# A change to a kernel

A Trainium2 kernel in raw Bass. Each change is traced through the code before it is run; then its result is given, and at the end why.

## The inputs

From the reference program:

~~~python
D_MODEL = 1024
BATCH = 1
SEQ = 256
DEPTH = 2
CHUNK = 64
N_MIXERS = 2
RMS_EPS = 1e-6
SWA_WINDOW = 128
SWA_CHUNKS = SWA_WINDOW // CHUNK
A_HEADS = 16
A_KV_HEADS = 4
A_GROUP = A_HEADS // A_KV_HEADS
A_HEAD_DIM = 64
A_Q_DIM = A_HEADS * A_HEAD_DIM
A_KV_DIM = A_KV_HEADS * A_HEAD_DIM
A_QKV_DIM = A_Q_DIM + 2 * A_KV_DIM
B_QK_HEADS = 8
B_V_HEADS = 16
B_HEAD_DIM = 128
B_QK_DIM = B_QK_HEADS * B_HEAD_DIM
B_V_DIM = B_V_HEADS * B_HEAD_DIM
B_CONV_DIM = 2 * B_QK_DIM + B_V_DIM
B_IN_DIM = B_CONV_DIM + B_V_DIM + 2 * B_V_HEADS
CONV_WIDTH = 4
D_FF_DENSE = 2816
N_EXPERTS = 8
TOP_K = 2
D_FF_EXPERT = 3584
kernel_name = 'hybrid_swa_sink_gdn_moe_trunk'
_drawn_inputs = setup_inputs
def setup_inputs(seed: int = 0) -> dict:
    key = jax.random.key(seed)
    ks = jax.random.split(key, 24)
    n_a = (DEPTH + 1) // 2
    n_b = DEPTH // 2
    f32 = jnp.float32
    def w(k, shape, fan_in):
        return jax.random.normal(k, shape, f32) * (fan_in ** -0.5)
    dt = jnp.exp(jax.random.uniform(ks[9], (n_b, B_V_HEADS), f32, np.log(1e-3), np.log(1e-1)))
    return {
        'x': jax.random.normal(ks[0], (BATCH, SEQ, D_MODEL), f32),
        'norm_g': 1.0 + 0.02 * jax.random.normal(ks[1], (DEPTH, 2, D_MODEL), f32),
        'final_norm_g': 1.0 + 0.02 * jax.random.normal(ks[2], (D_MODEL,), f32),
        'attn_w_qkv': w(ks[3], (n_a, D_MODEL, A_QKV_DIM), D_MODEL),
        'attn_b_qkv': 0.02 * jax.random.normal(ks[4], (n_a, A_QKV_DIM), f32),
        'attn_sinks': 0.5 * jax.random.normal(ks[5], (n_a, A_HEADS), f32),
        'attn_w_o': w(ks[6], (n_a, A_Q_DIM, D_MODEL), A_Q_DIM),
        'dn_w_in': w(ks[7], (n_b, D_MODEL, B_IN_DIM), D_MODEL),
        'dn_conv_w': w(ks[8], (n_b, CONV_WIDTH, B_CONV_DIM), CONV_WIDTH),
        'dn_a_log': jnp.log(jax.random.uniform(ks[10], (n_b, B_V_HEADS), f32, 1.0, 16.0)),
        'dn_dt_bias': dt + jnp.log(-jnp.expm1(-dt)),
        'dn_norm_g': 1.0 + 0.02 * jax.random.normal(ks[11], (n_b, B_HEAD_DIM), f32),
        'dn_w_o': w(ks[12], (n_b, B_V_DIM, D_MODEL), B_V_DIM),
        'ffn_w_gate': w(ks[13], (n_a, D_MODEL, D_FF_DENSE), D_MODEL),
        'ffn_w_up': w(ks[14], (n_a, D_MODEL, D_FF_DENSE), D_MODEL),
        'ffn_w_down': w(ks[15], (n_a, D_FF_DENSE, D_MODEL), D_FF_DENSE),
        'moe_w_router': w(ks[16], (n_b, D_MODEL, N_EXPERTS), D_MODEL),
        'moe_w_gate': w(ks[17], (n_b, N_EXPERTS, D_MODEL, D_FF_EXPERT), D_MODEL),
        'moe_w_up': w(ks[18], (n_b, N_EXPERTS, D_MODEL, D_FF_EXPERT), D_MODEL),
        'moe_w_down': w(ks[19], (n_b, N_EXPERTS, D_FF_EXPERT, D_MODEL), D_FF_EXPERT),
    }
def setup_inputs(seed=0):
    import zlib
    import numpy as np
    out = dict(_drawn_inputs(seed))
    spreads = {}
    factors = {}
    for name, (base, spread) in spreads.items():
        noise = np.random.default_rng([zlib.crc32(name.encode()), seed]).standard_normal(out[name].shape)
        drawn = base * np.exp(spread * noise) if base else spread * noise
        out[name] = jnp.asarray(drawn.astype(out[name].dtype))
    for name, factor in factors.items():
        out[name] = (out[name] * factor).astype(out[name].dtype)
    return out
~~~

## The kernel

This version passes the check below. Parts that the changes do not touch are left out, as marked.

~~~python
from contextlib import ExitStack
import numpy as np
import concourse.bass as bass
from concourse import mybir
ALU = mybir.AluOpType
ACT = mybir.ActivationFunctionType
F32 = mybir.dt.float32
F32R = mybir.dt.float32r
I32 = mybir.dt.int32
U32 = mybir.dt.uint32
AX_X = mybir.AxisListType.X
P = 128
SEQ = 256
TB = SEQ // P
D = 1024
# ... lines 16 to 32 left out
TILE, TILES = 32, 3
SLOTS = TILE * TILES
# ... lines 35 to 41 left out
def table():
# ... lines 43 to 52 left out
    parts["iota32"] = j % TILE + 0 * i
    parts["dump"] = np.where(j < TILES, 4 * (2 * SEQ + TILE * j + i % TILE), 0) + i // TILE
    at, out = 0, []
# ... lines 56 to 67 left out
def trunk(nc, x, norm_g, final_norm_g, w_qkv, b_qkv, sinks, w_o, w_in, conv_w, a_log, dt_bias, dn_norm_g,
          dn_w_o, f_gate, f_up, f_down, w_router, e_gate, e_up, e_down, tab, ali, out):
    sems = {}
    psum = nc.alloc_psum_tensor("banks", [P, 8 * 512], F32)
    bank = [psum[:, n * 512:(n + 1) * 512] for n in range(8)]
    products = psum[:, 0:TILES * 512].rearrange("p (t c) -> p t c", t=TILES)
    base = (nc.sbuf_base + 63) // 64 * 64
    KB = 1024
    def at(name, n, kb, dt=F32, parts=P):
# ... lines 77 to 83 left out
    X = at("X", TB * D, 112)[:, :].rearrange("p (b d) -> p b d", b=TB)
    tabs = at("tabs", 10 * P, 120)
    par = at("par", 964, 128)
    S = at("S", GH * BH, 131.875)[:, :].rearrange("p (h d) -> p h d", h=GH)
# ... lines 88 to 132 left out
    next_rows = at("next_rows", 2 * TILES, W0 + 30.25, I32)
    gather_rows = next_rows[:, TILES:2 * TILES]
    scatter_rows = at("scatter_rows", TILES, W0 + 30.3125, I32)
    dest = at("dest", TB * TURNS, W0 + 30.5)[:, :].rearrange("p (b e) -> p b e", b=TB)
    tilerow = at("tilerow", TB * TURNS * 2 * TILES, W0 + 30.75)[:, :].rearrange("p (b e t) -> p b e t", b=TB, t=2 * TILES)
# ... lines 138 to 142 left out
    xg = xg_rows[:, :].rearrange("p (t k s) -> p t k s", t=TILES, k=KT)
    ylast = at("ylast", TILES * 256, W0 + 26)
    yrow = at("yrow", TILES * 256, W0 + 33)
    zeros = at("zeros", D, W0 + 0)
    chosen = at("chosen", 2 * TB * D, W0 + 0)[:, :].rearrange("p (k b d) -> p k b d", k=2, b=TB)
    esil = at("esil", TILES * 512, W0 + 36)[:, :].rearrange("p (t c) -> p t c", t=TILES)
    ehid = at("ehid", TILES * 256, W0 + 57)
    ehT = [at(f"ehT{n}", TILES * 256, W0 + 60 + 3 * n) for n in range(2)]
    selr = at("selr", TB * TILES * P, W0 + 54)[:, :].rearrange("p (b t s) -> p b t s", b=TB, t=TILES)
    selTr = at("selTr", TB * TILES * P, W0 + 66)
    late = at("late", 2 * P, W0 + 70)
    iota32, dump = late[:, 0:P], late[:, P:P + 2 * TILES]
# ... lines 155 to 177 left out
    cmb = small(TB)
# ... lines 179 to 183 left out
    own, earlier = ranks[:, 0:3 * NE], ranks[:, 3 * NE:6 * NE]
# ... lines 185 to 192 left out
    with ExitStack() as ctx:
        def sem(name):
            if name not in sems:
                sems[name] = ctx.enter_context(nc.semaphore(name))
            return sems[name]
# ... lines 198 to 278 left out
        LAST_BANKS = (6, 7, 0, 1, 2, 3, 4, 5)
# ... lines 280 to 299 left out
        def _(sp):
            x_rows = x[0].rearrange("(b p) d -> p b d", p=P)
            sp.dma_start(ident, tab[:, 0:P]).then_inc(ident_loaded, 16)
            sp.dma_start(X[:, :, 0:D // 2], x_rows[:, :, 0:D // 2]).then_inc(x_loaded, 16)
            sp.dma_start(grow[:, :], norm_g.rearrange("l n (k p) -> (l n k) p", p=P)).then_inc(sem("rows_loaded"), 16)
            sp.dma_start(cwrow[:, :], conv_w[0].rearrange("w (t c) -> (w t) c", c=P)).then_inc(sem("rows_loaded"), 16)
            sp.dma_start(X[:, :, D // 2:], x_rows[:, :, D // 2:]).then_inc(x_late, 16)
# ... lines 307 to 394 left out
        def _(pool):
# ... lines 396 to 471 left out
            def body(it, last):
# ... lines 473 to 476 left out
                for t in range(TILES):
# ... lines 478 to 480 left out
                if not last:
# ... lines 482 to 484 left out
                    for t in range(TILES):
# ... lines 486 to 499 left out
        def _(act):
# ... lines 501 to 521 left out
            def sum_squares():
                for b in range(TB):
                    i = act.activation(squares[:, b, :], X[:, b, :], ACT.Square, accum_out=ms[:, b:b + 1])
# ... lines 525 to 640 left out
            for g in range(GROUPS):
# ... lines 642 to 680 left out
                for lv in range(1, LEVELS):
                    u = g * (LEVELS - 1) + lv - 1
                    if lv < LEVELS - 1:
                        for q in range(2):
                            act.wait_ge(*((sem("TT_ready"), 4 * (u - 1) + 2 * q + 2) if lv > 1 else (sem("TT0_ready"), 2 * g + 2)))
                            for b in range(TB):
                                n_ = slice(4 * b + 2 * q, 4 * b + 2 * q + 2)
# ... lines 688 to 693 left out
                    if more and lv == 1:
                        projected(g + 1, 1)
                    ahead(2 + lv)
                act.wait_ge(sem("wT_psum"), g + 1)
                for b in range(TB):
                    i = act.copy(wT[:, 4 * b:4 * b + 4, :], four(4 + b))
                i.then_inc(sem("wT_ready"), 1)
                for b in range(TB):
                    act.wait_ge(sem("v_psum"), g * TB + b + 1)
                    act.copy(vnew, bank[2].rearrange("p (h d) -> p h d", h=GH)).then_inc(sem("v_ready"), 1)
                    act.wait_ge(sem("o_psum"), g * TB + b + 1)
                    for h in range(GH):
                        i = act.activation(osq[:, h * P:(h + 1) * P], bank[b][:, h * P:(h + 1) * P], ACT.Square,
                                           accum_out=ss8[:, 4 * b + h:4 * b + h + 1])
                    i.then_inc(sem("sq_ready"), 1)
                    if b == 0:
                        ahead(9)
            outputs_hi(GROUPS - 1)
            hi_panels.upto(P_MOE - 1)
            for j in range(4):
                act.wait_ge(sem("hT_psum"), 13 + j)
                act.copy(hTf[:, 2 * j:2 * j + 2, :], bank[j].rearrange("p (k t) -> p k t", k=2)).then_inc(sem("hTf_ready"), 1)
            for b in range(TB):
                act.wait_ge(sem("h2_ready"), b + 1)
                act.copy(h2hi[:, b, :], H3[:, b, :]).then_inc(sem("h2hi_ready"), 1)
            def silu(used, wide_):
                n_ = 512 if wide_ else 256
                act.wait_ge(panel_used, used)
                act.activation(esil[64:P, :, 0:n_], products[0:64, :, 0:n_], ACT.Silu).then_inc(sem("esil_ready"), 1)
            def picked_rows(done):
                for h in range(2):
                    act.wait_ge(sem("pick_psum"), done + (h + 1))
                    act.copy(picked[:, h * 512:(h + 1) * 512], bank[6 + h]).then_inc(sem("picked_ready"), 1)
            def gathered_sb():
                for h in range(2):
                    act.wait_ge(sem("gath_psum"), h + 1)
                    rows_ = bank[6 + h].rearrange("p (k s) -> p k s", k=4)[:, :, 0:SLOTS]
                    act.copy(xg[:, :, 4 * h:4 * h + 4, :].rearrange("p t k i -> p k t i"),
                             rows_.rearrange("p k (t i) -> p k t i", t=TILES)).then_inc(sem("xg_ready"), 1)
            def output_row(used, dst, name):
                act.wait_ge(panel_used, used)
                act.copy(dst[:, 0:512], bank[4])
                act.copy(dst[:, 512:768], bank[5][:, 0:256]).then_inc(sem(name), 1)
            def body(it, last):
                def used(i):
                    return it * EP + (B_MOE + i)
                output_row(used(0), yrow, "yrow_ready")
                silu(used(G1 + 8), True)
                if last:
                    act.wait_ge(sem("selT_psum"), 1)
                    act.copy(selTr[:, 0:512], bank[6])
                    act.copy(selTr[:, 512:768], bank[7][:, 0:256]).then_inc(sem("selT_ready"), 1)
                silu(used(G2 + 8), True)
                silu(used(G3 + 4), False)
                if last:
                    return
                silu(used(GN + 8), True)
            act.wait_ge(sem("route_dve"), 1)
            act.activation(e2[:, 0:2], e2[:, 0:2], ACT.Exp).then_inc(sem("route_act"), 1)
            picked_rows(0)
            gathered_sb()
            silu(P_MOE + 8, True)
            act.wait_ge(sem("npass_ready"), 1)
            final = last_turn(act)
            with act.Fori(0, final) as it:
# ... lines 759 to 765 stand in the diff
            chain = [0]
            def link(i):
                chain[0] += 1
                i.then_inc(sem("dve_chain"), 1)
                dve.wait_ge(sem("dve_chain"), chain[0])
            def lo(n, v):
                if v == 0:
                    h_ = slice(0, PANEL // 2)
                    dve.wait_ge(sem("first_half_hi"), 1)
                    dve.tensor_tensor(wlo[:, h_], raw[:, h_], whi[:, h_].bitcast(F32), ALU.subtract)\
                        .then_inc(sem("first_half_lo"), 1)
                    h_ = slice(PANEL // 2, PANEL)
                    dve.wait_ge(hi_ready, 1)
                    dve.tensor_tensor(wlo[:, h_], raw[:, h_], whi[:, h_].bitcast(F32), ALU.subtract).then_inc(lo_ready, 1)
                    return
                dve.wait_ge(hi_ready, v + 1)
                dve.tensor_tensor(slot(wlo, n, SPLIT), slot(raw, n, RAW), slot(whi, n, SPLIT).bitcast(F32),
                                  ALU.subtract).then_inc(lo_ready, 1)
            lo_panels = Split(lo)
            def split_lo(norm):
                for j in range(4):
                    dve.wait_ge(sem("xhi_ready"), 4 * norm + j + 1)
                    for k in range(2 * j, 2 * j + 2):
                        s_ = slice(k * SEQ, (k + 1) * SEQ)
                        i = dve.scalar_tensor_tensor(out=xlo[:, s_], in0=bank[j][:, k % 2 * SEQ:(k % 2 + 1) * SEQ],
                                                     scalar=gcol[:, norm * KT + k:norm * KT + k + 1],
                                                     in1=xhi[:, s_].bitcast(F32), op0=ALU.mult, op1=ALU.subtract)
                    i.then_inc(sem("xlo_ready"), 1)
            def add_y(used, nth):
                for h in range(2):
                    dve.wait_ge(*((panel_used, used) if h else (sem("half_rows"), nth)))
                    for b in range(TB):
                        s_ = X[:, b, h * 512:(h + 1) * 512]
                        i = dve.tensor_tensor(s_, s_, bank[4 + 2 * b + h], ALU.add)
                    i.then_inc(sem("x_ready"), 1)
            dve.memset(spare[:, :].bitcast(F32), 0.0).then_inc(sem("spare_ready"), 1)
            dve.memset(sa[:, 0:1], 0.0).then_inc(sem("warm_ready"), 1)
            dve.memset(kT[:, :, 0:CHUNK], 0.0)
            dve.memset(vsh[0:HD, 0, :], 0.0).then_inc(sem("pads_ready"), 1)
            dve.wait_ge(sem("rows_psum"), 1)
            dve.tensor_copy(convw, bank[4][:, 4 * KT:4 * KT + P])
            dve.tensor_copy(gcol, bank[4][:, 0:4 * KT]).then_inc(sem("gcol_ready"), 1)
            dve.wait_ge(sem("gcol_ready"), 1)
            split_lo(0)
            for c in range(3):
                lo_panels.upto(min(2 * c + 3, P_WO))
                dve.wait_ge(panel_used, 2 * c + 2)
                dve.wait_ge(sem("rs_ready"), 1)
                dve.wait_ge(bias_loaded, 48)
                for b in range(TB):
                    s_ = slice(QKV_COLS[c], QKV_COLS[c] + 512)
                    i = dve.scalar_tensor_tensor(out=qkv[:, b, s_], in0=bank[4 + 2 * (c % 2) + b],
                                                 scalar=rs[:, b:b + 1], in1=bqkv[:, s_], op0=ALU.mult, op1=ALU.add)
                i.then_inc(sem("qkv_ready"), 1)
            for f in (7, 9):
                dve.wait_ge(sem("head_psum"), f + 1)
                dve.tensor_copy(head_dst(f), head_src(f)).then_inc(sem("head_sb_late"), 1)
            dve.wait_ge(bias_loaded, 48)
            sk2 = sink16.rearrange("p (j r) -> p r j", r=2)
            for r in range(2):
                i = dve.tensor_copy(sink8[r * HD:(r + 1) * HD, :], sk2[r * HD:(r + 1) * HD, r, :])
            link(i)
            def largest(n):
                dve.wait_ge(sem("score_psum"), n + 1)
                for h in range(2):
# ... lines 831 to 874 left out
            for c in range(FCH + 1):
                if c < FCH:
# ... lines 877 to 879 left out
                    for b in range(TB):
                        s_ = slice(b * 256, b * 256 + 256)
# ... lines 882 to 930 left out
            def outputs_lo(g):
                for f in range(2):
                    dve.wait_ge(sem("onhi_ready"), 2 * g + f + 1)
                    s_ = slice(f * 512, (f + 1) * 512)
                    dve.tensor_tensor(onlo[:, s_], bank[f], onhi[:, s_].bitcast(F32), ALU.subtract).then_inc(sem("onlo_ready"), 1)
            def add_outputs(g, h, first_bank):
                dve.wait_ge(panel_used, WO[g, h] + 1)
                for b in range(TB):
                    s_ = X[:, b, h * 512:(h + 1) * 512]
# ... lines 940 to 954 left out
            for g in range(GROUPS):
# ... lines 956 to 988 left out
                def shared(b, m):
                    kk = bank[2 + b].rearrange("p (k m f) -> p k m f", k=2, m=2)[:, :, m, :]
                    return kk.unsqueeze(2).broadcast_to([P, 2, 2, P])
                def by_pairs(t, b):
                    return t[:, 4 * b:4 * b + 4, :].rearrange("p (k r) f -> p k r f", r=2)
                for b in range(TB):
                    i = dve.tensor_tensor(by_pairs(A, b), shared(b, 1), by_pairs(EB, b), ALU.mult)
                i.then_inc(sem("A_ready"), 1)
                dve.wait_ge(sem("A_ready"), g + 1)
                level0 = tb_("level0").unsqueeze(1).broadcast_to([P, GH, P])
                eye = ident.unsqueeze(1).broadcast_to([P, GH, P])
                for b in range(TB):
                    dve.tensor_tensor(T[:, 4 * b:4 * b + 4, :], A[:, 4 * b:4 * b + 4, :], level0, ALU.mult)\
                        .then_inc(sem("T0_ready"), 1)
                dve.wait_ge(sem("masked"), g + 1)
                for b in range(TB):
                    i = dve.tensor_tensor(by_pairs(attnT, b), shared(b, 0), by_pairs(E, b), ALU.mult)
                i.then_inc(sem("attn_ready"), 1)
                dve.wait_ge(sem("attn_ready"), g + 1)
                for b in range(TB):
                    dve.wait_ge(sem("TT0_psum"), 2 * g + b + 1)
                    dve.tensor_tensor(TT[:, 4 * b:4 * b + 4, :], eye, bank[b].rearrange("p (n f) -> p n f", n=4), ALU.subtract)\
                        .then_inc(sem("TT0_ready"), 1)
                ahead(2)
                for lv in range(1, LEVELS):
                    u = g * (LEVELS - 1) + lv - 1
                    for q in range(2):
                        dve.wait_ge(sem("P_psum"), 2 * u + q + 1)
                        p_ = bank[2 + q][:, 0:128].rearrange("p (h f) -> p h f", h=2)
                        if lv < LEVELS - 1:
                            same = tb_(f"level{lv}")[:, 0:64].unsqueeze(1).broadcast_to([P, 2, 64])
                            i = dve.tensor_tensor(Pc[:, 2 * q:2 * q + 2, :], p_, same, ALU.mult)
                        else:
                            i = dve.tensor_copy(Pc[:, 2 * q:2 * q + 2, :], p_)
                        i.then_inc(sem("P_ready"), 1)
                    if lv == 1:
                        dve.wait_ge(sem("TT0_ready"), 2 * g + 2)
                    for q in range(2):
                        dve.wait_ge(sem("dTT_psum"), 2 * u + q + 1)
                        for b in range(TB):
                            d_ = of_blocks(bank[2 + 2 * b + q][:, 0:128].rearrange("p (h f) -> p h f", h=2), lv, None)
                            t_ = of_blocks(TT[:, 4 * b + 2 * q:4 * b + 2 * q + 2, :], lv, 1)
                            dve.tensor_tensor(t_, t_, d_, ALU.subtract).then_inc(sem("TT_ready"), 1)
                    if g and lv == 3:
                        add_outputs(g - 1, 1, lambda b, h: 6 + b).then_inc(sem("outputs_added"), 1)
                    ahead(2 + lv)
                for b in range(TB):
                    if b == 0:
                        dve.wait_ge(sem("s_psum"), g + 1)
                        dve.tensor_copy(S, bank[3].rearrange("p (h d) -> p h d", h=GH)).then_inc(sem("S_ready"), 1)
                    elif g + 1 < GROUPS:
                        z_scaled(g + 1)
                    dve.wait_ge(sem("rs_ready"), 3 + 3 * g + 2 + b)
                    o3 = otmp[b][:, :].rearrange("p (h d) -> p h d", h=GH)
                    link(dve.tensor_tensor(o3, bank[b].rearrange("p (h d) -> p h d", h=GH),
                                           r8[:, 4 * b:4 * b + 4].unsqueeze(2).broadcast_to([P, GH, BH]), ALU.mult))
                    z_ = group_part(g)[:, b, :]
                    dve.wait_ge(sem("zg_ready"), g + 1)
                    dve.tensor_tensor(z_, z_, otmp[b][:, :], ALU.mult).then_inc(sem("o_done"), 1)
                    if b == 0:
                        ahead(9)
            outputs_lo(GROUPS - 1)
            lo_panels.upto(P_MOE - 1)
            for h in range(2):
                add_outputs(GROUPS - 1, h, lambda b, h: 4 + 2 * b + h).then_inc(sem("x_ready"), 1)
            dve.wait_ge(sem("x_ready"), 6)
# ... lines 1055 to 1063 stand in the diff
                dve.scalar_tensor_tensor(out=H3[:, b, :], in0=X[:, b, :], scalar=rs[:, b:b + 1], in1=gain3[:, :],
                                         op0=ALU.mult, op1=ALU.mult).then_inc(sem("h2_ready"), 1)
            def h2_low(b):
                dve.wait_ge(sem("h2hi_ready"), b + 1)
                dve.tensor_tensor(h2lo[:, b, :], H3[:, b, :], h2hi[:, b, :].bitcast(F32), ALU.subtract).then_inc(sem("h2lo_ready"), 1)
            def hidden(u, even, wide_, earlier_=True):
                k_, n_ = (8, 512) if wide_ else (4, 256)
                by_row = lambda t, s: t[64:P, :, s * n_ // 2:(s + 1) * n_ // 2].rearrange("p t (j k) -> p t k j", k=k_)
                eT = ehT[0 if even else 1]
                dve.wait_ge(sem("esil_ready"), u + 1)
                if earlier_:
                    dve.wait_ge(sem("ehT_ready"), u)
                for s in range(2):
                    i = dve.tensor_tensor(ehid[64 * s:64 * s + 64, 0:TILES * n_ // 2].rearrange("p (t k j) -> p t k j", t=TILES, k=k_),
                                          by_row(products, s), by_row(esil, s), ALU.mult)
                i.then_inc(sem("ehid_ready"), 1)
                dve.wait_ge(sem("ehid_ready"), u + 1)
                dve.transpose(eT[:, 0:TILES * n_ // 2], ehid[:, 0:TILES * n_ // 2]).then_inc(sem("ehT_ready"), 1)
            def select(turn):
                for b in range(TB):
                    i = dve.tensor_scalar(sel[:, b, :], tb_("iota"), pos[:, b, bass.ds(turn, 1)], None, ALU.is_equal)
                return i
            def select32(turn):
                for b in range(TB):
                    i = dve.tensor_scalar(sel32[:, b, :], iota32, pos32[:, b, bass.ds(turn, 1)], None, ALU.is_equal)
                return i
            def select_last(turn):
                for b in range(TB):
                    for t in range(TILES):
                        i = dve.tensor_scalar(selr[:, b, t, :], iota32, float(TILE * t), pos[:, b, bass.ds(turn, 1)],
                                              ALU.add, ALU.is_equal)
                i.then_inc(sem("selr_ready"), 1)
            def add_chosen():
                dve.wait_ge(sem("chosen_loaded"), 16)
                for k in range(2):
                    for b in range(TB):
                        i = dve.scalar_tensor_tensor(out=X[:, b, :], in0=chosen[:, k, b, :], scalar=gt[:, 2 * k + b:2 * k + b + 1],
                                                     in1=X[:, b, :], op0=ALU.mult, op1=ALU.add)
                    link(i)
            def body(it, last):
                if last:
                    select_last(it)
                hidden(it * ECH + 1, False, True)
                if not last:
                    dve.wait_ge(sem("numbers_read"), it + 1)
                    select32(it + 1).then_inc(sem("sel_ready"), 1)
                hidden(it * ECH + 2, True, True)
                if not last:
                    dve.wait_ge(sem("y_stored"), it * 48 + 112)
                    dve.tensor_copy(scatter_rows[:, :], next_rows[:, 0:TILES]).then_inc(sem("scatter_rows_ready"), 1)
                    dve.wait_ge(sem("scatter_rows_ready"), it + 2)
                    next_turn_rows(it + 1, it + 2).then_inc(sem("numbers_read"), 1)
                hidden(it * ECH + 3, False, False)
                if not last:
                    dve.wait_ge(sem("rows_gathered"), it * 16 * TILES + 16 * TILES + 16)
                    for t in range(TILES):
                        i = dve.transpose(xg[:, t, :, :], picked[:, t * 256:(t + 1) * 256].rearrange("p (j k) -> p k j", k=KT))
                    i.then_inc(sem("xg_ready"), 2)
                if last:
                    add_chosen()
                    return
                hidden(it * ECH + 4, True, True)
            def next_turn_rows(turn, count):
                dve.wait_ge(sem("numbers_psum"), count)
                e_ = bank[6][:, 0:TURNS * 2 * TILES].rearrange("p (e t) -> p e t", t=2 * TILES)[:, bass.ds(turn, 1), :]
                return dve.scalar_tensor_tensor(out=next_rows[:, :].unsqueeze(1), in0=e_, scalar=4.0, in1=dump.unsqueeze(1),
# ... lines 1130 to 1154 left out
            h2_low(0)
            dve.wait_ge(sem("gates_psum"), 5)
            by_block = lambda t: t.rearrange("p (b e) -> p b e", b=TB)
            dve.tensor_reduce(cnt, bank[0][:, 2 * NE:3 * NE], AX_X, ALU.max)
            link(dve.tensor_tensor(pos[:, :, 0:NE], by_block(bank[0][:, 0:TB * NE]), by_block(msk), ALU.mult))
            link(dve.tensor_scalar(pos[:, :, 0:NE], pos[:, :, 0:NE], -1.0, None, ALU.add))
            select(0).then_inc(sem("sel_ready"), 1)
            h2_low(1)
            for p in range(1, PASSES):
                dve.tensor_scalar(pos[:, :, p * NE:(p + 1) * NE], pos[:, :, 0:NE], -float(p * SLOTS), None, ALU.add)
            dve.tensor_scalar(pos[:, :, TURNS:], pos[:, :, 0:1], -float(PASSES * SLOTS), None, ALU.add)
            dve.tensor_scalar(tmp8[:, 0:1], cnt, 2.0 * SLOTS + 0.5, 1.0, ALU.is_gt, ALU.mult)
            link(dve.tensor_scalar(cnt, cnt, float(SLOTS) + 0.5, 1.0, ALU.is_gt, ALU.mult))
            link(dve.tensor_tensor(cnt, cnt, tmp8[:, 0:1], ALU.add))
            link(dve.tensor_copy(npass[:, :], cnt))
            dve.tensor_copy(cnt, cnt).then_inc(sem("npass_ready"), 1)
            dve.wait_ge(sem("late_loaded"), 16)
            dve.tensor_scalar(over1, pos, TILE - 0.5, 1.0, ALU.is_gt, ALU.mult)
            link(dve.tensor_scalar(over2, pos, 2 * TILE - 0.5, 1.0, ALU.is_gt, ALU.mult))
            link(dve.scalar_tensor_tensor(out=pos32, in0=over1, scalar=-float(TILE), in1=pos, op0=ALU.mult, op1=ALU.add))
            link(dve.scalar_tensor_tensor(out=pos32, in0=over2, scalar=-float(TILE), in1=pos32, op0=ALU.mult, op1=ALU.add))
            select32(0)
            link(dve.tensor_reduce(rowcol[:, 2:3], tb_("tri"), AX_X, ALU.add))
            for b in range(TB):
                i = dve.tensor_scalar(rowcol[:, b:b + 1], rowcol[:, 2:3], -1.0, 128.0 + b * P, ALU.mult, ALU.add)
            link(i)
            for b in range(TB):
                i = dve.tensor_scalar(dest[:, b, 0:NE], oh2[:, b * NE:(b + 1) * NE], float(SEQ), rowcol[:, b:b + 1], ALU.mult, ALU.add)
            link(i)
            for p in range(1, PASSES):
                i = dve.tensor_copy(dest[:, :, p * NE:(p + 1) * NE], dest[:, :, 0:NE])
            link(i)
            link(dve.scalar_tensor_tensor(out=dest, in0=dest, scalar=-2.0 * SEQ, in1=pos[:, :, 0:TURNS],
                                          op0=ALU.add, op1=ALU.subtract))
            lists = ((0, dest), (TILES, rowcol[:, 0:TB].unsqueeze(2).broadcast_to([P, TB, TURNS])))
            for t, rows_ in lists:
                dve.tensor_tensor(tilerow[:, :, :, t + 1], rows_, over1[:, :, 0:TURNS], ALU.mult)
                i = dve.tensor_tensor(tilerow[:, :, :, t + 2], rows_, over2[:, :, 0:TURNS], ALU.mult)
            link(i)
            for t, rows_ in lists:
                i = dve.tensor_tensor(tilerow[:, :, :, t], rows_, tilerow[:, :, :, t + 1], ALU.subtract)
            link(i)
            for t, rows_ in lists:
                i = dve.tensor_tensor(tilerow[:, :, :, t + 1], tilerow[:, :, :, t + 1], tilerow[:, :, :, t + 2], ALU.subtract)
            link(i)
            link(dve.tensor_copy(scatter_rows[:, :], dump[:, 0:TILES]))
            dve.tensor_copy(rowcol[:, 2:3], rowcol[:, 2:3]).then_inc(sem("scatter_rows_ready"), 1)
            dve.wait_ge(sem("route_act"), 1)
            link(dve.tensor_scalar(gt[:, 0:2], e2[:, 0:2], 1.0, None, ALU.add))
            link(dve.reciprocal(gt[:, 0:2], gt[:, 0:2]))
            link(dve.tensor_tensor(gt[:, 2:4], gt[:, 0:2], e2[:, 0:2], ALU.mult))
            for b in range(TB):
                e_ = slice(b * NE + NE - 1, b * NE + NE)
                i = dve.tensor_scalar(cmb[:, b:b + 1], oh1[:, e_], gt[:, b:b + 1], None, ALU.mult)
            link(i)
            for b in range(TB):
                e_ = slice(b * NE + NE - 1, b * NE + NE)
                i = dve.scalar_tensor_tensor(out=cmb[:, b:b + 1], in0=oh2[:, e_], scalar=gt[:, 2 + b:3 + b], in1=cmb[:, b:b + 1],
                                             op0=ALU.mult, op1=ALU.add)
            link(i)
            next_turn_rows(0, 1).then_inc(sem("numbers_read"), 1)
            hidden(0, True, True, False)
            dve.wait_ge(sem("npass_ready"), 1)
            final = last_turn(dve)
            with dve.Fori(0, final) as it:
# ... lines 1220 to 1231 stand in the diff
            dve.wait_ge(gain_loaded, 32)
            dve.wait_ge(sem("rs_ready"), 5 + 3 * GROUPS)
            for b in range(TB):
                dve.scalar_tensor_tensor(out=H3[:, b, :], in0=X[:, b, :], scalar=rs[:, b:b + 1], in1=gain3[:, :],
                                         op0=ALU.mult, op1=ALU.mult).then_inc(sem("h_ready"), 1)
        @block.tensor
        def _(pe):
            def triple(ps, lhs_hi, lhs_lo, n, cols, start, stop):
                wh, wl = slot(whi, n, SPLIT)[:, cols], slot(wlo, n, SPLIT)[:, cols]
                pe.matmul(ps, lhs_hi, wh, start=start, stop=False)
                pe.matmul(ps, lhs_hi, wl, start=False, stop=False)
                return pe.matmul(ps, lhs_lo, wh, start=False, stop=stop)
            def xT(k, b):
                s_ = slice(k * SEQ + b * P, k * SEQ + (b + 1) * P)
                return xhi[:, s_], xlo[:, s_]
            def use(n):
                pe.wait_ge(lo_ready, n + 1)
            def first_panel(outs):
                for k0 in (0, 2):
                    pe.wait_ge(*((lo_ready, 1) if k0 else (sem("first_half_lo"), 1)))
                    pe.wait_ge(sem("xlo_ready"), k0 // 2 + 1)
                    for b in range(TB):
                        for k in (k0, k0 + 1):
                            i = triple(outs[b], *xT(k, b), 0, slice(k * 512, (k + 1) * 512), k == 0, False)
                i.then_inc(panel_used, 1)
                return 1
            def wide_panel(n, half, outs):
                if n == 0:
                    return first_panel(outs)
                use(n)
                for b in range(TB):
                    for k in range(4):
                        kt = half * 4 + k
                        if n < 2 and b == 0 and k % 2 == 0:
                            pe.wait_ge(sem("xlo_ready"), kt // 2 + 1)
                        i = triple(outs[b], *xT(kt, b), n, slice(k * 512, (k + 1) * 512), kt == 0, kt == KT - 1)
                i.then_inc(panel_used, 1)
                return n + 1
            def narrow_panel(n, outs, norm=None):
                use(n)
                for b in range(TB):
                    for k in range(KT):
                        if norm is not None and b == 0 and k % 2 == 0:
                            pe.wait_ge(sem("xlo_ready"), 4 * norm + k // 2 + 1)
                        i = triple(outs[b], *xT(k, b), n, slice(k * 256, (k + 1) * 256), k == 0, k == KT - 1)
                i.then_inc(panel_used, 1)
                return n + 1
            def row_half(n, b, lhs, first, last):
                use(n)
                for k in range(2):
                    for h in range(2):
                        i = triple(bank[4 + 2 * b + h], *lhs(k, b), n, slice(k * 1024 + h * 512, k * 1024 + (h + 1) * 512),
                                   first and k == 0, last and k == 1)
                return i
            def last_rows(n, lhs):
                use(n)
                for h in range(2):
                    for b in range(TB):
                        for k in range(2):
                            i = triple(bank[4 + 2 * b + h], *lhs(k, b), n, slice(k * 1024 + h * 512, k * 1024 + (h + 1) * 512),
                                       False, k == 1)
                    i.then_inc(panel_used if h else sem("half_rows"), 1)
                return n + 1
            def row_panel(n, lhs, first, last):
                for b in range(TB):
# ... lines 1297 to 1320 left out
            transposed(X, 0)
# ... lines 1322 to 1396 left out
            transposed(X, 1)
            def hT(k, b):
                s_ = slice(k * SEQ + b * P, k * SEQ + (b + 1) * P)
# ... lines 1400 to 1414 left out
            transposed(X, 2)
            def beta_decay():
# ... lines 1417 to 1419 left out
                for k in range(KT):
                    s_, x_ = slice(k * 2 * VH, (k + 1) * 2 * VH), slice(k * SEQ, (k + 1) * SEQ)
# ... lines 1422 to 1437 left out
            def project(g, i):
# ... lines 1439 to 1449 left out
                if m < 2:
                    for k in range(KT):
                        if g == 0 and i == 0 and k % 2 == 0:
                            pe.wait_ge(sem("xlo_ready"), 8 + k // 2 + 1)
                        i_ = triple(bank[6 + b][:, m * 256:(m + 1) * 256], *xT(k, b), nn, slice(k * 256, (k + 1) * 256),
                                    k == 0, k == KT - 1)
                else:
                    for k in range(4):
                        kt = m % 2 * 4 + k
                        i_ = triple(bank[6 + b], *xT(kt, b), nn, slice(k * 512, (k + 1) * 512), kt == 0, kt == KT - 1)
                if b == 1:
                    i_.then_inc(panel_used, 1)
            def output(g, i, o_):
# ... lines 1463 to 1466 left out
                for k in range(4):
                    s_ = slice(k * SEQ + b * P, k * SEQ + (b + 1) * P)
                    i_ = triple(o_, onhi[:, s_], onlo[:, s_], nn, slice(k * 512, (k + 1) * 512), k == 0, k == 3)
# ... lines 1470 to 1503 left out
            for g in range(GROUPS):
# ... lines 1505 to 1578 left out
                for lv in range(1, LEVELS):
# ... lines 1580 to 1601 left out
                    for q in range(2):
                        pe.wait_ge(sem("P_ready"), 2 * u + q + 1)
                        pe.wait_ge(sem("T_ready"), 2 * u + q + 1)
                        for h in (2 * q, 2 * q + 1):
                            for b in range(TB):
                                k_ = slice(64 * b, 64 * b + 64)
# ... lines 1608 to 1645 left out
            transposed(X, 3)
# ... lines 1647 to 1660 left out
            def token_tile(first, t, q, width):
                at_ = t * width
                return bank[first + at_ // 512][TILE * q:TILE * (q + 1), at_ % 512:at_ % 512 + width]
            def gate_up(n0, done, first, end, wide_=True):
                k_, n_ = (2, 512) if wide_ else (4, 256)
                for i in range(first // 2, end // 2):
# ... lines 1667 to 1670 left out
                    for k in range(k_):
                        kt = k_ * i + k
                        for t in range(TILES):
                            for q in range(4):
                                last = pe.matmul(bank[t][TILE * q:TILE * (q + 1), 0:n_].rearrange("p (s c) -> p s c", s=2),
# ... lines 1676 to 1678 left out
            def down(n0, done, u, even, m0, m1, wide_, first, last):
                pe.wait_ge(sem("ehT_ready"), u + 1)
                eT = ehT[0 if even else 1]
                for m in range(m0, m1):
                    n = n0 + m
                    pe.wait_ge(*expert_landed(n, done))
                    w = expert_slot(n)
                    for k in range(2):
                        for t in range(TILES):
                            h_ = (t * (8 if wide_ else 4) + 2 * m + k) * TILE
                            for q in range(4):
                                at_ = k * 1024 + q * 256
                                i = pe.matmul(token_tile(4, t, q, 256), eT[:, h_:h_ + TILE], w[:, at_:at_ + 256],
                                              start=first and m == 0 and k == 0 and t % 2 == 0, stop=last and m == m1 - 1 and k == 1, skip_group_check=t % 2 == 1)
                    i.then_inc(panel_used, 1)
            def hidden_done(u):
                pe.wait_ge(sem("ehid_ready"), u + 1)
            def row_numbers():
                for b in range(TB):
                    i = pe.matmul(bank[6][:, 0:TURNS * 2 * TILES], sel32[:, b, :], tilerow[:, b, :, :].rearrange("p e t -> p (e t)"),
                                  start=b == 0, stop=b == TB - 1)
                i.then_inc(sem("numbers_psum"), 1)
            def pick(tokens):
                pe.wait_ge(sem("sel_ready"), tokens + 1)
                for h in range(2):
                    s_ = slice(h * 512, (h + 1) * 512)
                    for b in range(TB):
                        pe.matmul(bank[6 + h], sel[:, b, :], h2hi[:, b, s_], start=b == 0, stop=False)
                        i = pe.matmul(bank[6 + h], sel[:, b, :], h2lo[:, b, s_], start=False, stop=b == TB - 1)
                    i.then_inc(sem("pick_psum"), 1)
            def gather():
                by_block = picked[:, :].rearrange("p (r k) -> p k r", k=KT)
                for h in range(2):
                    pe.wait_ge(sem("picked_ready"), 2)
                    for k in range(4):
                        i = pe.transpose(bank[6 + h][:, k * P:(k + 1) * P], by_block[:, 4 * h + k], ident)
                    i.then_inc(sem("gath_psum"), 1)
            def body(it, last):
                hidden_done(it * ECH)
                gate_up(B_MOE + G1, it, 0, 8)
                pe.wait_ge(sem("yrow_ready"), it + 1)
                down(B_MOE + D0, it, it * ECH, True, 0, 3, True, True, False)
                if last:
                    pe.wait_ge(sem("selr_ready"), 1)
                    for t in range(TILES):
                        for b in range(TB):
                            k = t * TB + b
                            i = pe.transpose(bank[6 + k // 4][:, k % 4 * P:(k % 4 + 1) * P], selr[:, b, t, :], ident)
                    i.then_inc(sem("selT_psum"), 1)
                down(B_MOE + D0, it, it * ECH, True, 3, 4, True, False, False)
                if last:
                    pe.wait_ge(sem("selT_ready"), 1)
                hidden_done(it * ECH + 1)
                gate_up(B_MOE + G2, it, 0, 8)
                pe.wait_ge(sem("ehT_ready"), it * ECH + 2)
                if not last:
                    pe.wait_ge(sem("sel_ready"), it + 2)
                    row_numbers()
                down(B_MOE + D1, it, it * ECH + 1, False, 0, 4, True, False, False)
                if not last:
                    pe.wait_ge(sem("numbers_read"), it + 2)
                hidden_done(it * ECH + 2)
                gate_up(B_MOE + G3, it, 0, 4, False)
                down(B_MOE + D2, it, it * ECH + 2, True, 0, 4, True, False, False)
                if not last:
                    pe.wait_ge(sem("xg_ready"), it * 2 + 4)
                hidden_done(it * ECH + 3)
# ... lines 1746 to 1752 stand in the diff
            keep_clock(6, bank[1])
            pe.wait_ge(sem("xg_ready"), 2)
            gate_up(P_MOE, 0, 0, 4)
            pe.wait_ge(sem("scatter_rows_ready"), 1)
            row_numbers()
            gate_up(P_MOE, 0, 4, 8)
            pe.wait_ge(sem("numbers_read"), 1)
            pe.wait_ge(sem("npass_ready"), 1)
            final = last_turn(pe)
            for it in range(NE - 2):
                body(it, False)
            with pe.Fori(NE - 2, final) as it:
                body(it, False)
# ... lines 1766 to 1777 stand in the diff
_SINGLE = ["attn_w_qkv", "attn_w_o", "dn_w_in", "dn_w_o", "ffn_w_gate", "ffn_w_up", "ffn_w_down",
           "moe_w_gate", "moe_w_up", "moe_w_down"]
def kernel(**inputs):
    import concourse.bacc as _bacc
    from concourse.bass_utils import run_bass_kernel_spmd as _run
    nc = _bacc.Bacc("TRN2", target_bir_lowering=False, num_devices=1)
    arrays, args = {}, []
    def given(name, a):
        arrays[name] = a
        return nc.dram_tensor(name, a.shape, mybir.dt.from_np(a.dtype), kind="ExternalInput").ap()
    for name in _INS:
        a = given(f"in_{name}_dram", np.ascontiguousarray(inputs[name]))
        args.append(a[0] if name in _SINGLE else a)
    args.append(given("table_dram", table()))
    args.append(given("alibi_dram", alibi()))
    args.append(nc.dram_tensor("out_0_dram", (1, SEQ, D), F32, kind="ExternalOutput").ap())
    trunk(nc, *args)
    r = _run(nc, [arrays], core_ids=[0])
    return r.results[0]["out_0_dram"]
~~~

## The check

Each version is built for the chip and then run in the instruction-level simulator with its race detector on. The run must end, and the outputs must be finite and agree with the reference within bounds. A version can fail by a data race, a semaphore race, a deadlock, NaN or inf, wrong values, a read of memory that it has not written, or a refusal by the build. The simulator fills memory that was never written with NaN and refuses most reads of bytes that still belong to an earlier tile. The race detector takes semaphore waits and drains, with what follows from them, as order. Queue order serves between TensorE's matmuls and transposes, except in the row-tile case below; on another engine it does not order a compute instruction's write after an earlier compute instruction's read, whatever the distance. It also counts as data races, when nothing orders them, two engines on one PSUM bank and 32-partition quadrant, reads included; two matmuls from different row tiles of one tiling mode into one bank and quadrant; and two Pool instructions in which different Q7 cores both read or both write the same 16 partitions, the cores being counted from each operand's start partition. A wait on an engine's compute instruction covers its earlier compute instructions. Most reads of SBUF or PSUM bytes last written under another tensor's name are refused, padding included.

## Change 1, to the kernel above

~~~diff
--- before.py
+++ after.py
@@ -759,7 +759,7 @@
                 body(it, False)
             body(final, True)
             output_row(final * EP + (P_MOE + EP), ylast, "ylast_ready")
-            act.wait_ge(sem("last_added"), 4)
+            act.wait_ge(sem("last_added"), 2)
             act.activation(squares[:, 0, :], X[:, 0, :], ACT.Square, accum_out=ms[:, 0:1]).then_inc(sem("last_square_ready"), 1)
         @block.vector
         def _(dve):
@@ -1055,9 +1055,6 @@
             for b in range(TB):
                 i = dve.tensor_tensor_reduce(H3[:, b, :], X[:, b, :], X[:, b, :], 1.0, 0.0, ALU.mult, ALU.add, ms[:, b:b + 1])
             i.then_inc(sem("ms_ready"), 1)
-            for h in range(2):
-                i = dve.memset(bank[4 + h], 0.0)
-            i.then_inc(sem("zeroed"), 1)
             dve.wait_ge(gain_loaded, 16)
             dve.wait_ge(sem("rs_ready"), 4 + 3 * GROUPS)
             for b in range(TB):
@@ -1220,12 +1217,13 @@
                 body(it, False)
             body(final, True)
             for b in range(TB):
-                for q in range(4):
-                    dve.wait_ge(sem("last_comb_psum"), 4 * b + q + 1)
-                    s_ = X[:, b, q * 256:(q + 1) * 256]
-                    dve.scalar_tensor_tensor(out=s_, in0=bank[LAST_BANKS[4 * b + q]][:, 0:256], scalar=cmb[:, b:b + 1], in1=s_,
+                dve.wait_ge(sem("last_comb_psum"), b + 1)
+                for h in range(2):
+                    s_ = X[:, b, h * 512:(h + 1) * 512].rearrange("p (q c) -> p q c", q=2)
+                    pair = psum[:, LAST_BANKS[4 * b + 2 * h] * 512:][:, 0:1024].rearrange("p (q c) -> p q c", q=2)[:, :, 0:256]
+                    dve.scalar_tensor_tensor(out=s_, in0=pair, scalar=cmb[:, b:b + 1], in1=s_,
                                              op0=ALU.mult, op1=ALU.add).then_inc(sem("last_added"), 1)
-            dve.wait_ge(sem("last_added"), 8)
+            dve.wait_ge(sem("last_added"), 4)
             link(dve.tensor_tensor_reduce(H3[:, 1, :], X[:, 1, :], X[:, 1, :], 1.0, 0.0, ALU.mult, ALU.add, ms[:, 1:2]))
             dve.wait_ge(sem("last_square_ready"), 1)
             dve.tensor_copy(ms[:, 1:2], ms[:, 1:2]).then_inc(sem("ms_ready"), 1)
@@ -1746,7 +1744,6 @@
                 if not last:
                     gate_up(B_MOE + GN, it, 0, 8)
                 down(B_MOE + (D3_LAST if last else D3), it, it * ECH + 3, False, 0, 2, False, False, True)
-            pe.wait_ge(sem("zeroed"), 1)
             pick(0)
             keep_clock(4, bank[1])
             gather()
@@ -1766,12 +1763,13 @@
             body(final, True)
             pe.wait_ge(sem("ylast_ready"), 1)
             for b in range(TB):
-                for q in range(4):
-                    p_ = slice(TILE * q, TILE * (q + 1))
-                    for t in range(TILES):
-                        i = pe.matmul(bank[LAST_BANKS[4 * b + q]][:, 0:256], selTr[p_, (t * TB + b) * P:(t * TB + b + 1) * P],
-                                      ylast[p_, t * 256:(t + 1) * 256], start=t == 0, stop=t == TILES - 1)
-                    i.then_inc(sem("last_comb_psum"), 1)
+                for t in range(TILES):
+                    for q in range(4):
+                        p_ = slice(TILE * q, TILE * (q + 1))
+                        i = pe.matmul(bank[LAST_BANKS[4 * b + q]][:, 0:256],
+                                      selTr[p_, (t * TB + b) * P:(t * TB + b + 1) * P], ylast[p_, t * 256:(t + 1) * 256],
+                                      start=t == 0, stop=t == TILES - 1)
+                i.then_inc(sem("last_comb_psum"), 1)
 _INS = ["x", "norm_g", "final_norm_g", "attn_w_qkv", "attn_b_qkv", "attn_sinks", "attn_w_o", "dn_w_in", "dn_conv_w",
         "dn_a_log", "dn_dt_bias", "dn_norm_g", "dn_w_o", "ffn_w_gate", "ffn_w_up", "ffn_w_down", "moe_w_router",
         "moe_w_gate", "moe_w_up", "moe_w_down"]
~~~

### Trace

1. Hunks in diff order.
   - ACT tail: the wait on `last_added` goes from 4 to 2, before `squares[:, 0, :]` and `ms[:, 0:1]` are written from `X[:, 0, :]`.
   - DVE before routing: the two memsets of banks 4 and 5 and the increment of `zeroed` go.
   - DVE tail: eight reads of 256 columns become four reads of `[P, 2, 256]` over two banks; `last_comb_psum` is waited as 1 and 2; `last_added` is waited as 4.
   - PE before `pick(0)`: the wait on `zeroed` goes.
   - PE tail: `t` becomes the outer loop and `q` the inner one; one increment of `last_comb_psum` per `b` instead of four.

2. Who needed the zeros in banks 4 and 5? First candidate: accumulation in `down`. The first call has `first=True`, and `start=first and m == 0 and k == 0 and t % 2 == 0`. `token_tile(4, t, q, 256)` gives t=0 bank 4 columns 0-255, t=1 bank 4 columns 256-511, t=2 bank 5 columns 0-255. For m=0, k=0 the order is t=0 with q=0..3, all with start, then t=1 without, then t=2 with start. The Trainium skill's PSUM page says that a first matmul clears the bits of the whole bank on the quadrants it writes. So t=0 at quadrant q clears the bits that t=1 meets at quadrant q, and t=1 overwrites. At k=1 both t=0 and t=1 add. The next turn starts again with `first=True`. No zero is needed here. Each q is a column tile over all 128 rows of `eT`, so no row tiles mix.

3. Second candidate: `output_row(used(0), yrow, "yrow_ready")` at it=0. PE waits `yrow_ready` at it+1 = 1 before the first `down`, so this copy reads banks 4 and 5 before any expert output exists. Formerly it read zeros. What does it read now? The last printed writers are the output projections of the last group, which DVE reads in `add_outputs(GROUPS - 1, h, lambda b, h: 4 + 2 * b + h)`. These give bank 4 (b=0, h=0) and bank 5 (b=0, h=1), 512 columns each through `output`, all partitions. The copy takes bank 4 columns 0-511 and bank 5 columns 0-255, all written and finite. The tensor name is the single `banks`, so no foreign name is involved. The printed uses in between are elsewhere: `hTf` from banks 0-3, `cnt` and `pos` from bank 0, `gate_up` in banks 0 to 2, `row_numbers` in bank 6, `pick` and `gather` in 6 and 7, `keep_clock` in bank 1. Lines 1647 to 1660 are left out.

4. Do those stale values reach the output? At turn 0 the row numbers are `scatter_rows` copied from `dump[:, 0:TILES]`. `dump` is 4 * (2 * SEQ + TILE * j + i % TILE) + i // TILE. For j=0, i=0 this is 2048, which is row 512, quarter 0. For j=2, i=127 it is 4 * (512 + 64 + 31) + 3 = 2431, row 607, quarter 3. All are at rows 512 to 607, past the 2 * SEQ = 512 rows that `chosen` holds (2 choices by 256 tokens). The numbers are distinct, so no row is written twice by one scatter. At it=1 the copy carries turn 0's result and `scatter_rows` comes from `next_rows` of turn 0. The stale values land only in the dump rows. The Pool lines that scatter are left out; the printed addresses settle the destination.

5. Is the ACT read of bank 4 at it=0 ordered after its writers? It waits `panel_used` at `used(0)` = B_MOE, reached by PE increments later than the projections in PE's order. DVE's reads of banks 4 and 5 precede `sel_ready`, which PE waits in `pick(0)` before the MoE panels. So DVE reads → `sel_ready` → PE → `panel_used` → ACT holds.

6. Did the `zeroed` wait cover anything else for PE? `pick(0)` writes banks 6 and 7, which DVE reads in `add_outputs` for b=1. `pick` begins with `pe.wait_ge(sem("sel_ready"), tokens + 1)`, incremented by `select(0)`, later on DVE than both `add_outputs` and the old memset. That wait implies everything the old one did. The only printed wait on `zeroed` is the removed one, and its increment goes with it; no wait is orphaned among the printed lines.

7. DVE neighbours of the removed memsets: `tensor_tensor_reduce` writes `H3[:, b, :]` with `ms_ready`, then `scalar_tensor_tensor` writes the same `H3` and reads `X`. Does the distance matter? The second waits `rs_ready` at 4 + 3 * GROUPS, the scale computed from `ms`. Its producer lines are left out, but the memset itself never carried an order for `H3`; it carried only `zeroed`, waited by PE.

8. PE tail, b=0: t=0 gives q=0..3 into banks 6, 7, 0, 1, start on each. t=1 gives the same four without start. t=2 stops them. For b=1 the banks are 2, 3, 4, 5. Could a start clear another open group's bits? The four groups open together lie in four different banks, and a zero region stays in its bank. Could two row tiles meet in one bank? Row tile q writes only `LAST_BANKS[4 * b + q]`; the eight entries are all different, so no. Every bank sees t=0, 1, 2 in turn from one row tile, so the sums are the same.

9. Are those banks free? Banks 6 and 7 held the transposed selections, copied by ACT, and PE waited `selT_ready`. Banks 0 to 2 were read by `silu` and `hidden`; the last `down` waits `ehT_ready` at u + 1, after both. Banks 4 and 5 are read by `output_row` into `ylast`, and PE waits `ylast_ready`. The reorder inside b writes no bank earlier than these waits.

10. One increment on the matmul t=2, q=3: does it cover rows q=0..2, given that queue order is not taken across row tiles? The wait is on an engine's instruction and covers its earlier ones. The Trainium skill's TensorE page also states that concurrent tiled matmuls finish in program order, so a single increment on the last one is sound. `last_comb_psum` reaches 1 after b=0 and 2 after b=1; DVE waits b + 1.

11. The DVE pair. b=0, h=0: `LAST_BANKS[0]` = 6, columns 3072 to 4095, banks 6 and 7. h=1: entry 2 = 0, banks 0 and 1. b=1, h=0: entry 4 = 2, banks 2 and 3. h=1: entry 6 = 4, banks 4 and 5. Each pair is adjacent and matches q=2h and 2h+1. The view `[P, 2, 512]` cut to 256 gives `[P, 2, 256]`; `s_` is X columns 512h to 512h+511 as `[P, 2, 256]`, so q's columns are 256q as before. Legal? There is one PSUM tensor input, and the pointer scalar `cmb` does not count. The Trainium skill's advanced page allows one instruction to read several banks, and fp32 offsets are aligned.

12. Collisions: during b=0's DVE reads (banks 6, 7, 0, 1) PE may write b=1 (2, 3, 4, 5). They are disjoint. During b=1's reads PE has finished. ACT at that time reads only SBUF.

13. `last_added`: two increments per b, so 2 means both halves of `X[:, 0, :]` are done, the ACT need. DVE goes on to write only `X[:, 1, :]`. The total is 4, and DVE's wait for 4 covers the b=1 writes before `tensor_tensor_reduce`. ACT writes `ms[:, 0:1]` and DVE `ms[:, 1:2]`, then `last_square_ready` joins them. The counts agree.

14. Weighing: no fault was found. The riskiest new access is ACT's first read of banks 4 and 5 with stale contents; it closes on the full 512-column projections and on `dump` sending the rows to 512 and beyond. The second is the interleaved row tiles, closed by eight distinct entries in `LAST_BANKS`. The remaining doubt is in left-out lines that might touch bank 4 or wait on the renumbered semaphores. The forecast is that the version passes.

Verdict before the run: it passes the check (chance of passing: 88 in 100).

### Result

The version passed the check. It also gave the right result on a Trainium2 chip.

## Why change 1 passed

A near version failed with a data race:

~~~text
PsumBankConflict: PSUM bank conflict (core 0): PE WRITE(banks) and the earlier PE WRITE(banks) both use PSUM bank 6, partitions 0-31, and nothing orders them: the earlier instruction is PE instruction #9716 and engine PE is only synchronized with PE instructions through #9715. PSUM collision: two Tensor Engine matmuls from different row tiles (stationary operands at SBUF partitions 0 and 32, tiling mode 32x128) write the same PSUM bank quadrant (partitions 0-127 and 0-127) without ordering. The PE array runs different row tiles of one tiling mode concurrently; on trn2 this is NRT error 1004 (PSUM_COLLISION) at 4 or more fp32 columns per matmul and silently wrong sums at 1-2 columns.
[cut]
~~~

From that version to this one (the hunks that bear on the fault; 2 others are left out):

~~~diff
--- before.py
+++ after.py
@@ -1223,6 +1220,7 @@
                 dve.wait_ge(sem("last_comb_psum"), b + 1)
                 for h in range(2):
-                    s_ = X[:, b, h * 512:(h + 1) * 512]
-                    dve.scalar_tensor_tensor(out=s_, in0=bank[LAST_BANKS[2 * b + h]], scalar=cmb[:, b:b + 1], in1=s_,
+                    s_ = X[:, b, h * 512:(h + 1) * 512].rearrange("p (q c) -> p q c", q=2)
+                    pair = psum[:, LAST_BANKS[4 * b + 2 * h] * 512:][:, 0:1024].rearrange("p (q c) -> p q c", q=2)[:, :, 0:256]
+                    dve.scalar_tensor_tensor(out=s_, in0=pair, scalar=cmb[:, b:b + 1], in1=s_,
                                              op0=ALU.mult, op1=ALU.add).then_inc(sem("last_added"), 1)
             dve.wait_ge(sem("last_added"), 4)
@@ -1770,7 +1767,7 @@
                     for q in range(4):
                         p_ = slice(TILE * q, TILE * (q + 1))
-                        i = pe.matmul(bank[LAST_BANKS[2 * b + q // 2]][:, q % 2 * 256:(q % 2 + 1) * 256],
+                        i = pe.matmul(bank[LAST_BANKS[4 * b + q]][:, 0:256],
                                       selTr[p_, (t * TB + b) * P:(t * TB + b + 1) * P], ylast[p_, t * 256:(t + 1) * 256],
-                                      start=t == 0 and q % 2 == 0, stop=t == TILES - 1, skip_group_check=q % 2 == 1)
+                                      start=t == 0, stop=t == TILES - 1)
                 i.then_inc(sem("last_comb_psum"), 1)
 _INS = ["x", "norm_g", "final_norm_g", "attn_w_qkv", "attn_b_qkv", "attn_sinks", "attn_w_o", "dn_w_in", "dn_conv_w",
~~~

The change interleaves four row tiles: within each `t`, `q` runs 0 to 3, with `selTr[p_, ...]` and `ylast[p_, ...]` at SBUF partitions 0, 32, 64 and 96. Every matmul writes all 128 output partitions, so two row tiles in one bank would collide.

The line that keeps them apart is `bank[LAST_BANKS[4 * b + q]][:, 0:256]`. For b=0 it gives banks 6, 7, 0, 1; for b=1, banks 2, 3, 4, 5. Each bank takes one row tile's three `t` terms.

The near version wrote `bank[LAST_BANKS[2 * b + q // 2]]`, so q=0 and q=1 at b=0 both hit bank 6 at different columns. The message names that: stationary operands at partitions 0 and 32, bank 6, the earlier matmul being PE #9716. Its tie to exactly t=0, q=0 and q=1 is likely, since the later id is not printed. The rule is in the message and in the PSUM skill page: different row tiles of one tiling mode may not write one bank and quadrant unordered; disjoint columns do not help.

The DVE side had to follow, with `pair` gathering two adjacent banks. The near version kept the memsets and the `zeroed` wait, so its run tells nothing about removing them. This version's own simulator and chip runs both passed without them.

The trace in hindsight. Step 8 decided it: it asked whether two row tiles meet in one bank and closed on eight distinct entries of `LAST_BANKS`. Step 11 recounts correctly: the pairs start at banks 6, 0, 2 and 4. Step 9 leaves bank 3 unmentioned, though b=1 writes it. Steps 3, 4 and 7 rested partly on left-out lines (1647 to 1660, the Pool scatter, the `rs_ready` producer). The passing check and the right chip result settle that reading banks 4 and 5 without the memset does no harm there. Step 14 ranked that read above the row tiles; the near version's failure was in the row tiles.

To carry over. When a matmul loop is reordered so that row tiles (operands at partitions 0, 32, 64, 96) alternate without waits, list the PSUM bank and quadrants of each and check that no two different row tiles of one tiling mode share a bank and quadrant; separate columns are not enough.
